# A change to a kernel

A Trainium2 kernel in raw Bass. Each change is traced through the code before it is run; then its result is given, and at the end why.

## The inputs

From the reference program:

~~~python
D_MODEL = 1024
BATCH = 1
SEQ = 512
DEPTH = 1
DEC_BATCH = 8
DEC_SEQ = 1
PAST_LEN = 2048
PAGE_SIZE = 128
D_MIX = 2 * D_MODEL
D_ATTN = D_MIX // 2
D_SSM = D_MIX - D_ATTN
MLA_HEADS = 8
QK_NOPE = 128
QK_ROPE = 64
V_HEAD = D_ATTN // MLA_HEADS
Q_RANK = 384
KV_RANK = 256
ROPE_THETA = 10000.0
SOFTMAX_SCALE = (QK_NOPE + QK_ROPE) ** -0.5
SSD_HEADDIM = 64
SSD_HEADS = D_SSM // SSD_HEADDIM
SSD_GROUPS = 2
HEADS_PER_GROUP = SSD_HEADS // SSD_GROUPS
D_STATE = 128
CONV_W = 4
CONV_DIM = D_SSM + 2 * SSD_GROUPS * D_STATE
CHUNK = 128
Q_BLOCK = 128
EPS = 1e-6
NEG_BIG = -1e30
SPLIT_POINTS = (Q_RANK,
                Q_RANK + KV_RANK,
                Q_RANK + KV_RANK + QK_ROPE,
                Q_RANK + KV_RANK + QK_ROPE + D_ATTN,
                Q_RANK + KV_RANK + QK_ROPE + D_ATTN + D_SSM,
                Q_RANK + KV_RANK + QK_ROPE + D_ATTN + D_SSM + CONV_DIM)
D_IN_PROJ = SPLIT_POINTS[-1] + SSD_HEADS
kernel_name = 'hymba_mla_ssd_decode_step'
~~~

The reference program's inputs, by name, type and shape:

~~~text
x_prompt: float32 [1, 512, 1024]
x_sample: float32 [8, 1, 1024]
cache_ckv: float32 [1, 160, 128, 256]
cache_krope: float32 [1, 160, 128, 64]
state_conv: float32 [1, 8, 3, 1536]
state_ssm: float32 [1, 8, 16, 64, 128]
page_table: int32 [8, 16]
norm_pre: float32 [1, 1024]
w_in: float32 [1, 1024, 4304]
q_a_norm: float32 [1, 384]
w_q_b: float32 [1, 384, 1536]
kv_a_norm: float32 [1, 256]
w_uk: float32 [1, 256, 8, 128]
w_uv: float32 [1, 256, 8, 128]
conv_w: float32 [1, 4, 1536]
conv_b: float32 [1, 1536]
dt_bias: float32 [1, 16]
a_log: float32 [1, 16]
d_skip: float32 [1, 16]
ssm_norm: float32 [1, 1024]
w_out: float32 [1, 2048, 1024]
norm_post: float32 [1, 1024]
~~~

## The kernel

This version passes the check below. Parts that the changes do not touch are left out, as marked.

~~~python
import concourse.bass as bass
from concourse import mybir
from contextlib import ExitStack
F = mybir.dt.float32
R = mybir.dt.float32r
I32 = mybir.dt.int32
ALU = mybir.AluOpType
ACT = mybir.ActivationFunctionType
AX = mybir.AxisListType
P = 128
D = 1024
NT, NB = 512, 8
TT = NT + NB
# ... lines 14 to 18 left out
CH, NCH = 128, 4
# ... lines 20 to 28 left out
ITEMS = ([("in", j) for j in range(10)] + [("qb", j) for j in range(6)] + [("in", j) for j in range(10, 34)]
         + [("out", h, m, k, 1 - k if h == 0 else k) for h in range(2) for m in range(8) for k in range(2)])
NIN = 40
UNIT0, _u = [], 0
for _it in ITEMS:
    UNIT0.append(_u)
    _u += {"in": 2, "qb": 4, "out": _it[3] if _it[0] == "out" else 0}[_it[0]]
UNIT0.append(_u)
NIN_UNITS = UNIT0[NIN]
# ... lines 38 to 45 left out
NORM_WIDTH = [D, QR, KVR, 512, 512, D]
SQ0 = [sum(NORM_TILES[:i]) for i in range(7)]
SUMS = [3, 2, 1, 0, 0, 12]
SUM0 = [sum(SUMS[:i]) for i in range(7)]
INV0 = [0, 2, 4, 6, 6, 6]
SHARE = 5
NOUT = 16
TOT0 = [0, 2, 4, 6, 6, 7]
RING = [("k", 0), ("k", 1)]
for _h in range(H):
# ... lines 56 to 67 stand in the diff
for _i, _it in enumerate(ITEMS[:NIN]):
    if _it[0] == "in" and TILES[_it[1]][0] in "zx":
        (ZT if TILES[_it[1]][0] == "z" else XI)[TILES[_it[1]][1]] = _i
TB = TT * 4
A_, B_, C_, D_, K_ = 0, 16 * TB, 32 * TB, 44 * TB, 56 * TB
F_ = K_ + 4 * TB
G_ = F_ + 24576
H_ = G_ + 36864
def build(nc, a):
    ctx = ExitStack()
    BASE = (nc.sbuf_base + 63) // 64 * 64
    def at(name, shape, dt, off):
        return nc.alloc_sbuf_tensor_at(name, shape, dt, offset=BASE + off).ap()
    def sem(name):
        return ctx.enter_context(nc.semaphore(name))
    xw_hi = at("xw_hi", [P, KD, TT], R, A_)
    xw_lo = at("xw_lo", [P, KD, TT], R, A_ + 8 * TB)
    xdt = at("xdt", [P, NCH, D], F, A_)
    st = at("st", [P, NCH, D], F, A_ + 16384)
    w_raw, w_hi, w_lo = [], [], []
    z = at("z", [P, 16, TT], F, B_)
    mix_hi = at("mix_hi", [P, 16, TT], R, B_)
    cosT = at("cosT", [P, TT], F, B_ + 4 * TB)
    sinT = at("sinT", [P, TT], F, B_ + 5 * TB)
    r_q = at("r_q", [P, TT], F, B_ + 6 * TB)
    r_kv = at("r_kv", [P, TT], F, B_ + 7 * TB)
    rot = at("rot", [P, 4, P], F, B_ + 8 * TB)
    dtw = at("dtw", [P, 6, 80], F, B_ + 9 * TB)
    sel = at("sel", [NB, GR, P], F, B_ + 10 * TB)
    cktok = at("cktok", [NB, KVR], F, B_ + 10 * TB + 1024)
    acT = at("acT", [64, P], F, B_ + 11 * TB)
    dsT = at("dsT", [32, NB], F, B_ + 11 * TB + 512)
    dsample = at("dsample", [NB, 32], F, B_ + 11 * TB + 544)
    aexp = at("aexp", [P, SH], F, B_ + 11 * TB + 704)
    w_ukT = at("w_ukT", [P, H, KVR], F, B_ + 12 * TB)
    xbc = at("xbc", [P, XT, TT], F, C_)
    sqa = at("sqa", [P, 4, TT], F, C_ + 6 * TB)
    first = at("first", [P, 6, TT], F, C_)
    qn_hi = at("qn_hi", [P, 3, TT], R, C_ + 6 * TB)
    qn_lo = at("qn_lo", [P, 3, TT], R, C_ + 9 * TB)
    mixlo_s = at("mixlo_s", [P, 8, TT], R, C_)
    bcs = [at(f"bcs{s}", [P, 4, NS], F, C_ + (8 + s) * TB) for s in range(2)]
    xraw = at("xraw", [P, KD, TT], F, D_)
    sqb = at("sqb", [P, 4, TT], F, D_ + 8 * TB)
    q = at("q", [P, XT, TT], F, D_)
    mixlo_a = at("mixlo_a", [P, 8, TT], R, D_)
    outp = ([at(f"outp{m}", [P, TT], F, D_ + (8 + m) * TB) for m in range(4)]
# ... lines 115 to 129 stand in the diff
    stS = at("stS", [P, XT, 3, NB], F, H_ + 5 * TB)
    cvs = at("cvs", [P, 2, XT, NB], F, H_ + 5 * TB + 1152)
    kn = at("kn", [P, 2, NT], F, G_ + 10240)
    pr = at("pr", [P, 2, 1280], F, G_)
    w_uv = [at(f"w_uv{s}", [P, 2, 512], F, G_ + 4096 * s) for s in range(2)]
    w_uk = at("w_uk", [P, 2, 2, NOPE], F, G_ + 14336)
    xres_g = at("xres_g", [P, 7, TT], F, G_)
    r_pre = at("r_pre", [P, TT], F, H_)
    xres_u = at("xres_u", [P, TT], F, H_ + TB)
    u = [at("u0", [P, TT], F, H_ + TB), at("u1", [P, TT], F, H_ + 2 * TB)]
    sq = [at("sq0", [P, TT], F, H_ + 3 * TB), at("sq1", [P, TT], F, H_ + 4 * TB)]
    xdte = [at("xdte0", [P, 512], F, H_ + 3 * TB), at("xdte1", [P, 512], F, H_ + 4 * TB)]
    sqs = at("sqs", [P, TT], F, H_ + 5 * TB)
    psm = at("psm", [P, 2, P], F, H_ + 3 * TB)
    ptb = at("ptb", [P, 2, P], F, H_ + 4 * TB)
    o_lat = at("o_lat", [P, KVR], F, H_ + 5 * TB)
    o = H_ + 6 * TB
    small = {}
    for name, shape in (("cm", [P, 5, P]), ("cols", [P, NCOL]), ("rows", [P, 2, SH]), ("qlp", [P, 2, NB, 32]),
# ... lines 149 to 163 left out
        if name == "olT":
            gacc = [at("gacc0", [P, NT], F, o), at("gacc1", [P, NT], F, H_ + 5 * TB)]
# ... lines 166 to 171 left out
    ident_r, mask_r = at("ident_r", [P, P], R, A_ + 32768), at("mask_r", [P, P], R, o)
# ... lines 173 to 175 left out
    cm, cols, rows, qlp, qrl, qru = (small[k] for k in ("cm", "cols", "rows", "qlp", "qrl", "qru"))
    ckbc, olT, xlast, dtt, nacum, toend, ealast = (small[k] for k in ("ckbc", "olT", "xlast", "dtt", "nacum", "toend", "ealast"))
    nmh, alpha, rs, lsum, epsc, nmx, rsum = (small[k] for k in ("nmh", "alpha", "rs", "lsum", "epsc", "nmx", "rsum"))
    rg = small["rg"]
    def col(c):
        return cols[:, c:c + 1]
    pm = ctx.enter_context(nc.psum_tensor("pm", [P, 4, 512], F))
    px = ctx.enter_context(nc.psum_tensor("px", [P, 4, 512], F))
    ac_dram = nc.dram_tensor("ac_dram", [NCH, SH, CH], F, kind="Internal").ap()
    ds_dram = nc.dram_tensor("ds_dram", [2, SH, NB], F, kind="Internal").ap()
# ... lines 186 to 192 stand in the diff
    s_out = sem("stored")
    s_acd, s_dsd, s_bcd = sem("acum_in_dram"), sem("dts_in_dram"), sem("bc_in_dram")
    s_dx, s_sts = sem("dx_loaded"), sem("conv_state_loaded")
    s_ea, s_bcs = [sem(f"ea_loaded{s}") for s in range(2)], [sem(f"bcs_loaded{s}") for s in range(2)]
    s_ssm, s_xr, s_cv = sem("final_state_stored"), sem("x_reloaded"), sem("conv_tail_stored")
    s_acb = [sem(f"acb_loaded{s}") for s in range(NDEC)]
    s_hl, s_hst = [sem(f"state_loaded{s}") for s in range(2)], [sem(f"state_stored{s}") for s in range(2)]
    a_mask, p_gt, a_gt, v_gr, a_gd, p_gb = (sem("mask_rounded"), sem("group_totals_full"),
                                                   sem("group_totals_rooted"), sem("group_factors_done"),
                                                   sem("group_diagonal_done"), sem("group_factors_spread"))
# ... lines 203 to 211 left out
    v_xlo, v_wlo, v_r, v_ev = sem("xw_lo_done"), sem("w_lo_done"), sem("norm_factor_done"), sem("projection_out")
# ... lines 213 to 217 left out
    v_cs, v_xdt, v_st, v_dm, v_y = sem("conv_sample_done"), sem("xdt_done"), sem("states_done"), sem("decay_cb_done"), sem("y_done")
# ... lines 219 to 224 left out
    g_acm, g_n, g_gate, g_order = sem("acum_masked"), sem("probs_normed"), sem("ssm_gated"), sem("pool_order")
    p_acc, p_half, p_ss, p_aux = sem("acc_full"), sem("out_first_half_used"), sem("square_totals"), sem("aux_full")
    p_sc, p_tr, p_pv, p_pn = sem("page_scored"), sem("prob_transposed"), sem("o_lat_transposed"), sem("page_values_done")
    v_upd = sem("o_lat_updated")
    v_scaled, g_scaled, g_fin = sem("out_scaled"), sem("last_out_scaled"), sem("last_out_done")
    p_tot, g_xe, v_gs, v_sn = sem("group_total"), sem("x_to_end_done"), sem("sample_gated"), sem("sample_normed")
    g_sqg, g_gm = sem("group_squares_added"), sem("ssm_normed")
    p_x, p_b, p_cb, p_st, p_y = sem("xs_transposed"), sem("b_transposed"), sem("cb_full"), sem("state_full"), sem("y_full")
    p_bct, p_v, p_os, p_ring = sem("bc_transposed"), sem("v_full"), sem("o_sample_full"), sem("ring_full")
    p_s, p_o = sem("s_full"), sem("o_full")
# ... lines 235 to 245 stand in the diff
        return [n for n, (item, k) in enumerate(SLOT) if item == i and r in (None, k // 8)]
    def sums(i, r):
        return [n for n, (item, k) in enumerate(VSLOT) if item == i and k // 8 == r]
    def poff(qb):
        return P * qb * (qb + 1) // 2
    def toff(kb):
        return 512 * kb - P * kb * (kb - 1) // 2
    block = ctx.enter_context(nc.Block())
    @block.sync
# ... lines 255 to 263 stand in the diff
            elif i >= 2:
                sp.wait_ge(v_wlo, i - 1)
            if it[0] == "in":
                sp.dma_start(w_raw[s], a["w_in"][it[1]]).then_inc(s_wl[s], 16)
            elif it[0] == "qb":
                sp.dma_start(w_raw[s][:, 0:768], a["w_qb"][it[1]]).then_inc(s_wl[s], 16)
            else:
                sp.dma_start(w_raw[s], a["w_out"][it[2], it[4]]).then_inc(s_wl[s], 16)
        def load_pages(n):
            g, p, s = n // NPAGE, n % NPAGE, n % 4
# ... lines 274 to 280 left out
        for k in range(4):
            sp.dma_start(xraw[:, 2 * k:2 * k + 2, :], a["xT"][:, 2 * k:2 * k + 2, :]).then_inc(s_x[k], 16)
            if k < 2:
                load_item(k)
# ... lines 285 to 291 left out
        for i in range(NIN):
            if i + 2 < NIN:
                load_item(i + 2)
# ... lines 295 to 298 left out
                sp.dma_start(ac_dram.rearrange("c h l -> (c h) l"), acT).then_inc(s_acd, 16)
                sp.dma_start(ds_dram.rearrange("k h b -> (k h) b"), dsT).then_inc(s_dsd, 16)
                sp.wait_ge(s_pt, 16)
            for n in steps(i + 1):
                load_pages(n)
        def load_dxs():
            for k in range(2):
                for hh in range(2):
                    sp.dma_start(dxs[64 * hh:64 * hh + 64, k, :, :],
                                 ds_dram[k].rearrange("(t u) b -> u t b", u=2)[hh].partition_broadcast(64)).then_inc(s_dx, 16)
# ... lines 309 to 315 stand in the diff
                sp.wait_ge(v_y, t - 1)
            for hh in range(2):
                sp.dma_start(ea[64 * hh:64 * hh + 64, t % 2, :].rearrange("p (c l) -> p c l", c=NCH - 1),
                             ac_dram[1:NCH, 2 * t + hh, :].partition_broadcast(64)).then_inc(s_ea[t % 2], 16)
        def load_uk(h):
            if h >= 2:
                sp.wait_ge(p_ring, RING_AT["k", h - 2] + 1)
            sp.dma_start(w_uk[:, h % 2], a["w_uk"][:, h]).then_inc(s_ukl[h % 2], 16)
        def load_state(b):
            if b >= 2:
# ... lines 326 to 339 left out
        sp.wait_ge(p_pn, 29)
        for k in range(2):
            sp.dma_start(w_uv[k], a["w_uv"][k]).then_inc(s_kv[k], 16)
        sp.wait_ge(p_pn, 2 * NPAGE)
        load_uk(0)
        load_uk(1)
        load_acb(0)
        load_acb(1)
        sp.wait_ge(p_pv, 2)
        sp.dma_start(stS, a["conv_state"]).then_inc(s_sts, 16)
# ... lines 350 to 355 stand in the diff
        load_state(0)
        sp.wait_ge(a_bct, 1)
        sp.dma_start(bc_dram, u[1][0:32, 0:P]).then_inc(s_bcd, 16)
        sp.wait_ge(s_bcd, 16)
# ... lines 360 to 365 stand in the diff
        sp.wait_ge(v_ck, 2)
        sp.dma_start(a["o_ckv"], ckv).then_inc(s_out, 16)
        sp.wait_ge(v_aux, X_CK)
        sp.dma_start(a["o_kr"], krz[0][0:ROPE, :]).then_inc(s_out, 16)
        sp.dma_start(a["o_xlast"], xlast).then_inc(s_out, 16)
        sp.wait_ge(p_st, 2 * NCH)
        load_state(1)
        load_uk(2)
        load_uk(3)
        sp.wait_ge(v_st, 2 * NCH)
# ... lines 376 to 383 stand in the diff
                store_state(b)
# ... lines 385 to 406 stand in the diff
        for i in range(NIN + 18, NIN + 26):
            load_item(i)
        def store_out(h, m):
            if m < SHARE:
                sp.wait_ge(v_fin, SHARE * h + m + 1)
            else:
                sp.wait_ge(g_fin, (8 - SHARE) * h + m - SHARE + 1)
            sp.dma_start(a["o_y"][:, m, halves[h]], outp[m][:, halves[h]]).then_inc(s_out, 16)
        for i in range(NIN + 26, len(ITEMS)):
            load_item(i)
        for h in range(2):
            for m in (0, 1, 5, 2, 3, 6, 4, 7):
                store_out(h, m)
        sp.wait_ge(s_ssm, 16)
        sp.wait_ge(s_cv, 16)
        for k in range(2):
            sp.wait_ge(s_hst[k], 16 * NB // 2)
        sp.wait_ge(s_out, 16 * 19)
    @block.scalar
    def _(act):
# ... lines 427 to 437 stand in the diff
            elif i >= 2:
                act.wait_ge(p_acc, UNIT0[i - 1])
            act.activation(w_hi[s][:, 0:n], w_raw[s][:, 0:n], ACT.Copy).then_inc(a_whi, 1)
        def square(inst, j, src):
            n, width = SQ0[inst] + j, NT if inst in (3, 4) else TT
            if inst == 0:
                act.activation((sqa, sqb)[j // 4][:, j % 4, :], src, ACT.Square).then_inc(a_sq, 1)
                return
            if inst in (3, 4):
                t = n - SQ0[3]
                act.wait_ge(p_st, 2 * NCH)
# ... lines 449 to 455 left out
        def out_square(j):
# ... lines 457 to 461 left out
            elif h:
                act.wait_ge(p_ss, 7)
            act.activation(sq[(SQ0[5] + j) % 2][:, halves[h]], pm[:, UNIT0[NIN + 2 * j] % 4, 0:HALF], ACT.Square).then_inc(a_sq, 1)
# ... lines 465 to 472 left out
        def group_root(g):
            act.wait_ge(p_gt, g + 1)
            act.activation(rg, px[:, 3, 4 * g:4 * g + 4], ACT.Sqrt, bias=epsc, scale=1.0 / NORM_WIDTH[3 + g]).then_inc(a_gt, 1)
        def group_diagonal(g):
            act.wait_ge(v_gr, g + 1)
            if g:
                act.wait_ge(p_gb, g)
            for c in range(NCH):
                act.activation(rdiag[:, P * c:P * c + P], cm[:, M_ID, :], ACT.Copy, scale=rg[:, c:c + 1]).then_inc(a_gd, 1)
        def group_copy(g):
            act.wait_ge(p_gb, g + 1)
            act.activation((r_pre, sqs)[g][:, 0:NT], pm[:, 0, :], ACT.Copy).then_inc(a_gb, 1)
        def tap(t):
            act.wait_ge(v_ev, UNIT0[XI[t]] + 2)
# ... lines 487 to 493 left out
        def silu_z(t):
            act.wait_ge(v_ev, UNIT0[ZT[t]] + 2)
# ... lines 496 to 501 left out
        def sample_exp(n):
            g, p = n // NPAGE, n % NPAGE
            act.wait_ge(v_smx, n + 1)
            act.activation(alpha[:, n:n + 1], nmh[:, g, p:p + 1], ACT.Exp, bias=nmh[:, g, p + 1:p + 2], scale=-1.0)\
# ... lines 506 to 508 left out
            act.activation(psm[:, n % 2, :], px[:, n % 2, 0:P], ACT.Exp, bias=nmh[:, g, p + 1:p + 2],
# ... lines 510 to 516 left out
        def first_hi(i):
            act.wait_ge(s_wl[i], 16)
            for part in range(2):
                c = slice(512 * part, 512 * part + 512)
                act.activation(w_hi[i][:, c], w_raw[i][:, c], ACT.Copy).then_inc(a_whi, 1)
# ... lines 522 to 533 left out
        for i in range(NIN):
# ... lines 535 to 538 left out
            if i + 2 < NIN:
                hi(i + 2)
# ... lines 541 to 556 left out
            if i == 10:
                act.wait_ge(v_dt, 1)
                act.activation(dtw[:, 3, :], dtw[:, 2, :], ACT.Exp).then_inc(a_dt, 1)
                act.wait_ge(s_rows, 16)
                act.activation(aexp, rows[:, 1, :], ACT.Exp).then_inc(a_dt, 1)
            if i == 12:
                act.wait_ge(v_dt, 4)
                act.activation(dtw[:, 3, 0:64], dtw[:, 1, 0:64], ACT.Exp).then_inc(a_dt, 1)
                act.activation(ealast, dtw[:, 2, 0:64], ACT.Exp).then_inc(a_dt, 1)
# ... lines 566 to 571 left out
                        if k >= 0:
                            silu_x(k)
                if i == XI[1] + t + 1:
                    for k in (t - 1, t):
                        if k < XT:
                            tap(k)
            if i in (ZT[7] + 1, ZT[11] + 1):
                for t in range(4, 8) if i == ZT[7] + 1 else range(8, 12):
                    silu_z(t)
        copy_ptb(NSTEP - 1)
# ... lines 582 to 588 stand in the diff
            act.wait_ge(s_hl[b % 2], 16 * (b // 2 + 1))
            for t in range(4 * (n % 2), 4 * (n % 2) + 4):
                act.activation(hring[b % 2][:, t, :], hring[b % 2][:, t, :], ACT.Copy, scale=dxs[:, 1, t, b:b + 1]).then_inc(a_h, 1)
        def gated_square(t):
            act.wait_ge(g_gate, t + 1)
            square(3 + t // 4, t % 4, xbc[:, t, 0:NT])
        def exp_ea(t):
            act.wait_ge(s_ea[t % 2], 32 * (t // 2 + 1))
            act.activation(ea[:, t % 2, :], ea[:, t % 2, :], ACT.Exp).then_inc(a_ea, 1)
        def copy_v(n):
# ... lines 599 to 605 left out
        def exps(h, b):
# ... lines 607 to 611 left out
            act.activation(pr[:, h % 2, i0:i0 + n], px[:, n_ % 3, 0:n], ACT.Exp, bias=nmx[:, k:k + 1], accum_out=rsum[:, k:k + 1])\
# ... lines 613 to 625 left out
        act.wait_ge(p_acc, NIN_UNITS)
# ... lines 627 to 633 left out
        for g in range(2):
            act.wait_ge(p_cb, g + 1)
            act.activation(cbt[:, g, :], px[:, 2 + g, :], ACT.Copy).then_inc(a_cp, 1)
        for t in range(12, 16):
            silu_z(t)
        act.wait_ge(v_cs, 1)
        act.activation(xbc[:, 0:8, NT:TT], cvs[:, 0, 0:8], ACT.Silu).then_inc(a_cvs, 1)
        act.activation(cvs[:, 1], cvs[:, 0], ACT.Silu).then_inc(a_cvs, 1)
        for n in range(8):
            copy_v(n)
            if n == 4:
                act.wait_ge(p_bct, 1)
# ... lines 646 to 653 stand in the diff
        copy_k(1)
        for s in range(-1, H):
            h = s + 1
            for b in range(4):
                if h < H:
                    exps(h, b)
                if s >= 0 and b >= 2:
                    copy_pt(s, b - 2)
# ... lines 662 to 708 stand in the diff
            if i == NIN + 4:
                act.wait_ge(p_tot, 1)
                act.activation(r_pre[:, 0:GR * NB], px[:, 0, 0:GR * NB], ACT.Sqrt, bias=epsc, scale=1.0 / 512).then_inc(a_rt, 1)
            if i == NIN + 6:
                act.wait_ge(v_sn, 1)
                act.activation(mix_hi[:, 8:16, NT:TT], gs, ACT.Copy).then_inc(a_mhi, 1)
            if i == NIN + NOUT + 3:
                out_root(0)
        out_root(1)
    @block.vector
    def _(dve):
# ... lines 720 to 724 left out
        def lo(i):
            s, n = slot(i), 768 if ITEMS[i][0] == "qb" else 1024
            dve.wait_ge(a_whi, i + 3)
            dve.tensor_tensor(w_lo[s][:, 0:n], w_raw[s][:, 0:n], w_hi[s][:, 0:n].bitcast(F), ALU.subtract)\
               .then_inc(v_wlo, 1)
        def evac(i):
            it = ITEMS[i]
            for r in range(UNIT0[i + 1] - UNIT0[i]):
# ... lines 733 to 737 left out
                n, h = UNIT0[i] + r, r % 2
                dve.wait_ge(p_acc, n + 1)
# ... lines 740 to 817 left out
        def first_lo(i):
            for part in range(2):
                c = slice(512 * part, 512 * part + 512)
                dve.wait_ge(a_whi, 2 * i + part + 1)
                last = dve.tensor_tensor(w_lo[i][:, c], w_raw[i][:, c], w_hi[i][:, c].bitcast(F), ALU.subtract)
                last.then_inc(v_wpart, 1)
            dve.wait_ge(v_wpart, 2 * i + 2)
            dve.nop().then_inc(v_wlo, 1)
# ... lines 826 to 839 left out
        for i in range(NIN):
            evac(i)
            if i + 2 < NIN:
                lo(i + 2)
# ... lines 844 to 866 left out
            if i == 10:
# ... lines 868 to 870 left out
                bias4 = rows[:, 0:1, :].to_broadcast([P, NCH, SH])
                link(dve.tensor_tensor(dtw[:, 0, 0:64].rearrange("p (c h) -> p c h", c=NCH),
                                       px[:, 0, 0:64].rearrange("p (c h) -> p c h", c=NCH), bias4, ALU.add))
# ... lines 874 to 953 left out
            c, g = n // 2, n % 2
            cs = slice(512 * g, 512 * g + 512)
            if c:
                link(dve.tensor_tensor(wide(u[0][:, 0:512]), wide(st[:, c - 1, cs]), head_wide(ealast, c, g), ALU.mult))
            dve.wait_ge(p_st, n + 1)
            if c:
                dve.tensor_tensor(st[:, c, cs], u[0][:, 0:512], px[:, n % 2, :], ALU.add).then_inc(v_st, 1)
            else:
                dve.tensor_copy(st[:, c, cs], px[:, n % 2, :]).then_inc(v_st, 1)
            dve.wait_ge(v_st, n + 1)
# ... lines 964 to 970 stand in the diff
            link(dve.scalar_tensor_tensor(xbc[:, t, 0:NT], xbc[:, t, 0:NT], col(C_D + t), px[:, 3, :], ALU.mult, ALU.add))
            link(dve.tensor_tensor(yt[:, CH:NT], pm[:, 0, CH:NT], ea[:, t % 2, :], ALU.mult))
            dve.tensor_tensor(xbc[:, t, CH:NT], xbc[:, t, CH:NT], yt[:, CH:NT], ALU.add).then_inc(v_y, 1)
        def dots(n):
            b, g = n // 2, n % 2
            dve.wait_ge(g_h, n + 1)
            for t in range(4 * g, 4 * g + 4):
                if n or t:
                    dve.wait_ge(v_dot, 8 * b + t)
# ... lines 980 to 1009 left out
        def gated(h):
            b = u[h % 2]
            if h == 1:
                dve.wait_ge(s_bcd, 16)
            link(dve.tensor_copy(b[:, NT:TT], z[:, h, NT:TT]))
            dve.wait_ge(p_o, 4 * h + 4)
            dve.tensor_tensor(b[:, 0:NT], pm[:, 3, :], z[:, h, 0:NT], ALU.mult).then_inc(v_mix, 1)
# ... lines 1017 to 1023 left out
        def group_inverse(g):
            dve.wait_ge(a_gt, g + 1)
            dve.reciprocal(rg, rg).then_inc(v_gr, 1)
        for n in range(2 * NCH):
# ... lines 1028 to 1035 left out
        state(2 * NCH - 1)
        for h in range(4):
            head(h)
# ... lines 1039 to 1042 left out
        for s in range(-1, H):
            h = s + 1
            for b in range(4):
                if h < H:
                    row_max(h, b)
                if b == 0 and 1 <= s <= 4:
                    y_pair(2 * s - 1)
                if h < H and b >= 2:
                    inverse_sum(h, b - 2)
            if h < H:
                inverse_sum(h, 2)
# ... lines 1054 to 1064 stand in the diff
                mix_low(s - 1)
            if s <= 3:
# ... lines 1067 to 1080 stand in the diff
        mix_low(H - 1)
        def finish(h, m):
            x = outp[m][:, halves[h]]
            dve.wait_ge(v_ev, NIN_UNITS + 8 * h + m + 1)
            dve.tensor_tensor(x, x, r_pre[:, halves[h]], ALU.mult).then_inc(v_scaled, 1)
        def residual(h, m):
# ... lines 1087 to 1096 stand in the diff
            if kk == 1:
                dve.wait_ge(a_sq, SQ0[5] + 8 * h + m + 1)
                dve.tensor_scalar(outp[m][:, halves[h]], pm[:, UNIT0[i] % 4, 0:HALF], col(C_PN + m), None, ALU.mult)\
                    .then_inc(v_ev, 1)
            if i == NIN + 5:
                sample_norm()
            if i == NIN + NOUT + 4:
                inverse(5, r_pre, (0,))
                dve.wait_ge(s_xr, 32)
            done = i - NIN - NOUT - 5
# ... lines 1107 to 1116 left out
    def _(pool):
# ... lines 1118 to 1136 left out
                pool.tensor_tensor(sqs, first_in, sq[(SQ0[inst] + j + 1) % 2], ALU.add).then_inc(g_sq, 1)
        for j in range(3):
            pool.wait_ge(a_sq, j + 2)
            if j:
                pool.wait_ge(g_sq, j)
            pool.tensor_tensor(sqs, sqa[:, 0, :] if j == 0 else sqs, sqa[:, j + 1, :], ALU.add).then_inc(g_sq, 1)
        for inst in range(1, 3):
            total(inst)
        for t in range(XT):
            pool.wait_ge(v_ev, UNIT0[XI[t]] + 2)
# ... lines 1147 to 1153 stand in the diff
            pool.wait_ge(v_xdt, n + 1)
            if n >= 2:
                pool.wait_ge(p_st, n - 1)
            pool.tensor_tensor(xdte[n % 2].rearrange("p (h e) -> p h e", e=HD),
# ... lines 1158 to 1165 stand in the diff
            k = 4 * (h % 2) + b
            pool.tensor_scalar(x, x, rsum[:, k:k + 1], 0.0, ALU.mult, ALU.add).then_inc(g_n, 1)
        def gate(t):
            pool.wait_ge(v_y, t + 1)
            pool.wait_ge(a_zs, 16)
            pool.tensor_tensor(xbc[:, t, 0:NT], xbc[:, t, 0:NT], z[:, 8 + t, 0:NT], ALU.mult).then_inc(g_gate, 1)
        def add_square(t):
            if t % 4 == 0:
                return
            pool.wait_ge(a_sq, SQ0[3] + t + 1)
# ... lines 1176 to 1180 left out
        def group_scale(t):
            pool.wait_ge(a_gb, t // 4 + 1)
            pool.tensor_tensor(xbc[:, t, 0:NT], xbc[:, t, 0:NT], (r_pre, sqs)[t // 4][:, 0:NT], ALU.mult).then_inc(g_gm, 1)
# ... lines 1184 to 1195 left out
            x = hring[b % 2][:, 4 * g:4 * g + 4, :]
            pool.tensor_tensor(x, x, xb, ALU.add).then_inc(g_h, 1)
        for s in range(-1, H):
            h = s + 1
            for b in range(4):
                if h < H:
                    norm(h, b)
                if b == 1 and 1 <= s <= 4:
                    gate(2 * s - 1)
            if s < 0:
# ... lines 1206 to 1228 stand in the diff
            if j == 0:
                pool.wait_ge(p_ss, 6)
            pool.wait_ge(g_sq, SUM0[5] + 6 * h + j)
            pool.tensor_tensor(sqs[:, hs], sq[SQ0[5] % 2][:, hs] if j == 0 else sqs[:, hs],
                               sq[(SQ0[5] + j + 1) % 2][:, hs], ALU.add).then_inc(g_sq, 1)
        def out_finish(h, m):
            x, n = outp[m][:, halves[h]], (8 - SHARE) * h + m - SHARE
            if m == SHARE:
                pool.wait_ge(s_xr, 32)
                pool.wait_ge(v_r, INV0[5] + h + 1)
# ... lines 1239 to 1253 left out
    def _(pe):
# ... lines 1255 to 1258 left out
        def project(i):
            it, s = ITEMS[i], i % 2
            place = {SLOT[n][1]: n for n in steps(i)}
            pe.wait_ge(v_wlo, i + 1)
            if i == 10:
                pe.wait_ge(v_qlo, 3)
            for r in range(UNIT0[i + 1] - UNIT0[i]):
                n, h = UNIT0[i] + r, r % 2
# ... lines 1267 to 1270 left out
                for k in range(nk):
                    c = slice(P * k, P * k + P) if it[0] == "in" else slice(P * (3 * (r // 2) + k), P * (3 * (r // 2) + k + 1))
                    last = three(pm[:, n % 4, 0:HALF], w_lo[s][:, c], w_hi[s][:, c], xl[:, k, halves[h]],
                                 xh[:, k, halves[h]], k == 0, k == nk - 1)
                    if k == nk - 1:
                        last.then_inc(p_acc, 1)
# ... lines 1277 to 1287 left out
        def first_two():
            for i, ks in ((0, range(4)), (1, range(4)), (0, (4, 5)), (1, (4, 5)), (0, (6, 7)), (1, (6, 7))):
                for k in ks:
# ... lines 1291 to 1294 left out
                    for h in range(2):
                        last = three(pm[:, 2 * i + h, 0:HALF], w_lo[i][:, c], w_hi[i][:, c], xw_lo[:, k, halves[h]],
                                     xw_hi[:, k, halves[h]], k == 0, k == KD - 1)
                        if k == KD - 1:
                            last.then_inc(p_acc, 1)
# ... lines 1300 to 1351 left out
        def extras(i):
# ... lines 1353 to 1363 left out
            if i == 10:
                pe.wait_ge(v_aux, X_KR)
                for c in range(NCH):
                    pe.transpose(px[:, 0, SH * c:SH * c + SH], first[0:SH, 5, CH * c:CH * c + CH], cm[0:SH, M_ID, 0:SH])
# ... lines 1368 to 1384 left out
            if i in (15, 16):
                for r in (2 * (i - 15), 2 * (i - 15) + 1):
                    pe.wait_ge(v_ev, UNIT0[14 + r // 2] + 2 * (r % 2) + 2)
# ... lines 1388 to 1421 left out
        for k in range(2):
            for c in range(2 * k, 2 * k + 2):
                for g in range(2):
                    last = pe.transpose(px[:, k, 256 * (c % 2) + P * g:256 * (c % 2) + P * g + P],
                                        xbc[:, 8 + g, CH * c:CH * c + CH], cm[:, M_ID, :])
            last.then_inc(p_b, 1)
        pe.wait_ge(v_ol, 4)
        for g in range(2):
            for c in range(NCH):
                cs = slice(CH * c, CH * c + CH)
                last = pe.matmul(px[:, 2 + g, cs], xbc[:, 8 + g, cs], xbc[:, 10 + g, cs], start=True, stop=True)
            last.then_inc(p_cb, 1)
        def xs_t(n):
# ... lines 1435 to 1438 left out
            for k in range(4):
                last = pe.transpose(pm[:, n % 2, P * k:P * k + P], xbc[:, 4 * g + k, CH * c:CH * c + CH], cm[:, M_ID, :])
# ... lines 1441 to 1450 left out
            pe.wait_ge(s_kv[k], 16)
            if n >= 2:
                pe.wait_ge(a_v, n - 1)
            for r in range(2):
                last = pe.matmul(pm[:, 2 + n % 2, :], ckv[:, r, P * c:P * c + P], w_uv[k][:, r, :], start=r == 0, stop=r == 1)
            last.then_inc(p_v, 1)
        def y_pair(t):
            g = t // 4
            pe.wait_ge(v_dm, 2 * t + 2)
            pe.wait_ge(v_st, 2 * NCH)
# ... lines 1461 to 1471 stand in the diff
            last.then_inc(p_y, 1)
        def ring_bank(use):
            n = RING_AT[use]
            if n >= 2:
# ... lines 1476 to 1487 stand in the diff
            pe.matmul(pm[:, 0, :], cm[:, M_ONE, :], rdiag, start=True, stop=True).then_inc(p_gb, 1)
        def keys(h):
            out = ring_bank(("k", h))
            pe.wait_ge(s_ukl[h % 2], 16 * (h // 2 + 1))
            for r in range(2):
                last = pe.matmul(out, w_uk[:, h % 2, r, :], ckv[:, r, 0:NT], start=r == 0, stop=r == 1)
            last.then_inc(p_ring, 1)
        def scores(h):
            pe.wait_ge(a_ring, RING_AT["k", h] + 1)
            for b in range(4):
# ... lines 1498 to 1520 left out
        for n in range(2 * NCH):
            values_up(n)
            state(n)
            if n + 2 < 2 * NCH:
# ... lines 1525 to 1529 left out
        pe.wait_ge(v_xdt, 2 * NCH)
# ... lines 1531 to 1537 left out
                                 olT[:, r, :, :].rearrange("p g (j k) -> p (g j) k", j=4)[:, :, h],
                                 start=r == 0, stop=r == 1)
        last.then_inc(p_os, 1)
        pe.wait_ge(v_st, 2 * NCH)
        pe.wait_ge(a_mask, 2)
        scores(0)
        pe.wait_ge(v_os, 1)
        pe.wait_ge(a_v, 8)
        for h in range(H):
            if h + 1 < H:
# ... lines 1548 to 1555 stand in the diff
            if h < 4:
                y_pair(2 * h)
# ... lines 1558 to 1565 stand in the diff
                y_pair(2 * h + 1)
        for i in range(NIN, len(ITEMS)):
            s, (_, h, m, kk, k2) = slot(i), ITEMS[i]
            n = UNIT0[i]
            pe.wait_ge(v_wlo, i + 1)
            if kk == 0 and n >= NIN_UNITS + 4:
                pe.wait_ge(v_ev, n - 3)
            if (h, m, kk) == (1, 0, 1):
                pe.wait_ge(v_mlo, 17)
            xl = (mixlo_a, mixlo_s)[k2]
            for k in range(8):
# ... lines 1577 to 1579 left out
                last = three(pm[:, n % 4, 0:HALF], w_lo[s][:, c], w_hi[s][:, c], xl[:, k, halves[h]],
                             mix_hi[:, 8 * k2 + k, halves[h]], kk == 0 and k == 0, kk == 1 and k == 7)
            last.then_inc(p_acc if kk == 1 else p_half, 1)
# ... lines 1583 to 1676 left out
~~~

## The check

Each version is built for the chip and then run in the instruction-level simulator with its race detector on. The run must end, and the outputs must be finite and agree with the reference within bounds. A version can fail by a data race, a semaphore race, a deadlock, NaN or inf, wrong values, a read of memory that it has not written, or a refusal by the build. The simulator fills memory that was never written with NaN and refuses most reads of bytes that still belong to an earlier tile. The race detector takes semaphore waits and drains, with what follows from them, as order. Queue order serves between TensorE's matmuls and transposes, except in the row-tile case below; on another engine it does not order a compute instruction's write after an earlier compute instruction's read, whatever the distance. It also counts as data races, when nothing orders them, two engines on one PSUM bank and 32-partition quadrant, reads included; two matmuls from different row tiles of one tiling mode into one bank and quadrant; and two Pool instructions in which different Q7 cores both read or both write the same 16 partitions, the cores being counted from each operand's start partition. A wait on an engine's compute instruction covers its earlier compute instructions. Most reads of SBUF or PSUM bytes last written under another tensor's name are refused, padding included.

## Change 1, to the kernel above

~~~diff
--- before.py
+++ after.py
@@ -56,12 +56,13 @@
     RING += [("t", _h, 0), ("t", _h, 1)] + ([("k", _h + 2)] if _h + 2 < H else []) + [("t", _h, 2), ("t", _h, 3)]
 RING_AT = {use: n for n, use in enumerate(RING)}
 FIRST_NEEDS = {(NIN, 0): 13, (NIN, 6): 14, (NIN, 7): 15, (NIN + 1, 7): 16}
-GROUP_SCALE = {5: (0, 1, 2), 6: (3, 4, 5), 7: (6, 7)}
-SSM_HIGH = {6: (0, 1, 2), 7: (3, 4, 5), 8: (6, 7)}
-SSM_LOW = {6: (0, 1), 7: (2, 3, 4), 8: (5, 6, 7)}
-NDEC = 4
-QUADS = {-1: (0, 1), 0: (2, 3, 4), 1: (5,), 2: (6,), 3: (7,), 4: (8, 9), 5: (10, 11), 6: (12, 13), 7: (14, 15)}
-STORES = {0: 0, 1: 1, 2: 2, 4: 3, 5: 4, 6: 5, 7: 6}
+GROUP_SCALE = {4: (0, 1, 2, 3), 6: (4, 5), 7: (6, 7)}
+SSM_HIGH = {5: (0, 1, 2), 6: (3,), 7: (4, 5, 6), 8: (7,)}
+SSM_LOW = {5: (0,), 6: (1, 2, 3), 7: (4,), 8: (5, 6, 7)}
+GROUP_AT = {3: 0, 5: 1}
+NDEC = 6
+QUADS = {-1: (0, 1), 0: (2, 3), 1: (4,), 2: (5,), 3: (6,), 4: (7, 8), 5: (9, 10, 11), 6: (12, 13), 7: (14, 15)}
+STORES = {0: 0, 1: 1, 3: 2, 4: 3, 5: 4, 6: 5, 7: 6}
 (X_KR, X_DT, X_AC, X_ACT, X_CK, X_RQ, X_QL, X_SELF) = (1, 2, 3, 4, 5, 6, 10, 11)
 ZT = {}
 XI = {}
@@ -115,15 +116,16 @@
             + [at(f"outp{m}", [P, TT], F, K_ + (m - 4) * TB) for m in range(4, 8)])
     ckv = at("ckv", [P, 2, TT], F, K_)
     krz = [at("krz0", [P, TT], F, K_ + 2 * TB), at("krz1", [P, TT], F, K_ + 3 * TB)]
-    for s, o in ((0, F_), (1, F_ + 4096), (2, A_), (3, A_ + 4096)):
+    for s, o, step in ((0, F_, 8192), (1, F_ + 4096, 8192), (2, A_, 4096), (3, A_ + 12288, 4096), (4, A_ + 24576, 4096)):
         w_raw.append(at(f"w_raw{s}", [P, 1024], F, o))
-        w_hi.append(at(f"w_hi{s}", [P, 1024], R, o + 8192))
-        w_lo.append(at(f"w_lo{s}", [P, 1024], R, o + 16384))
+        w_hi.append(at(f"w_hi{s}", [P, 1024], R, o + step))
+        w_lo.append(at(f"w_lo{s}", [P, 1024], R, o + 2 * step if s < 4 else C_ + 10 * TB))
     v = at("v", [P, NCH, H * VH], F, F_)
     pt = at("pt", [P, 1280], F, F_ + 16384)
     ea = at("ea", [P, 2, NT - CH], F, F_ + 21504)
     page = at("page", [P, 4, 4, 576], F, G_)
-    dec = at("dec", [P, NDEC, NT], F, G_ + 24576)
+    dec = ([at(f"dec{k}", [P, NT], F, G_ + 24576 + 2048 * k) for k in range(4)]
+           + [at("dec4", [P, NT], F, H_), at("dec5", [P, NT], F, H_ + 5 * TB)])
     cbt = at("cbt", [P, GR, NT], F, G_ + 16384)
     btok = at("btok", [P, NCH, GR, NS], F, G_ + 20480)
     hring = [at("hring0", [P, 8, NS], F, G_ + 32768), at("hring1", [P, 8, NS], F, G_ + 20480)]
@@ -186,7 +188,7 @@
     bc_dram = nc.dram_tensor("bc_dram", [4 * NB, NS], F, kind="Internal").ap()
     s_const = sem("const_loaded")
     s_x = [sem(f"x_loaded{k}") for k in range(4)]
-    s_wl = [sem(f"w_loaded{s}") for s in range(4)]
+    s_wl = [sem(f"w_loaded{s}") for s in range(5)]
     s_uk = sem("w_ukT_loaded")
     s_pt = sem("page_table_loaded")
     s_pl = [sem(f"page_loaded{s}") for s in range(4)]
@@ -235,11 +237,11 @@
     s_cols, s_rot, s_rows = sem("cols_loaded"), sem("rotations_loaded"), sem("rows_loaded")
     halves = [slice(0, HALF), slice(HALF, TT)]
     def slot(i):
-        return i % 2 if i < NIN else (i - NIN + 2) % 4
+        return i % 2 if i < NIN else (i - NIN + 2) % 5
     def loaded(i):
         if i < NIN:
             return 16 * (i // 2 + 1)
-        return 16 * ((i - NIN) // 4 + 1 + (NIN // 2 if slot(i) < 2 else 0))
+        return 16 * ((i - NIN) // 5 + 1 + (NIN // 2 if slot(i) < 2 else 0))
     def bank(use):
         return 1 + RING_AT[use] % 2
     def steps(i, r=None):
@@ -255,9 +257,9 @@
     def _(sp):
         def load_item(i):
             it, s = ITEMS[i], slot(i)
-            if i >= NIN + 4:
-                sp.wait_ge(v_wlo, i - 3)
-            elif i >= NIN + 2:
+            if i >= NIN + 5:
+                sp.wait_ge(v_wlo, i - 4)
+            elif i >= NIN + 3:
                 sp.wait_ge(p_o, 4 * H)
             elif i >= NIN:
                 sp.wait_ge(p_y, 8)
@@ -309,7 +311,7 @@
         def load_acb(h):
             if h >= NDEC:
                 sp.wait_ge(p_y, (h - NDEC) // 2 + 1)
-            sp.dma_start(dec[:, h % NDEC, :].rearrange("p (c l) -> p c l", c=NCH),
+            sp.dma_start(dec[h % NDEC].rearrange("p (c l) -> p c l", c=NCH),
                          ac_dram[:, h, :].partition_broadcast(P)).then_inc(s_acb[h % NDEC], 16)
         def load_ea(t):
             if t >= 2:
@@ -350,6 +352,7 @@
         load_dxs()
         load_acb(2)
         load_acb(3)
+        load_acb(4)
         sp.wait_ge(p_acc, NIN_UNITS)
         load_ea(0)
         load_ea(1)
@@ -360,6 +363,7 @@
         sp.wait_ge(p_cb, 2)
         sp.wait_ge(v_cs, 1)
         sp.wait_ge(g_last, XT)
+        load_acb(5)
         load_bcs(0)
         load_bcs(1)
         sp.dma_start(a["o_tail"], a["conv_tail"]).then_inc(s_cv, 16)
@@ -376,8 +380,8 @@
         sp.dma_start(a["o_ssm"], st[:, NCH - 1, :]).then_inc(s_ssm, 16)
         for s in range(H):
             if s < 3:
-                load_acb(4 * s + 4)
-                load_acb(4 * s + 5)
+                load_acb(4 * s + 6)
+                load_acb(4 * s + 7)
                 load_ea(2 * s + 2)
             if s in STORES:
                 b = STORES[s]
@@ -385,22 +389,23 @@
                 if b + 2 < NB:
                     load_state(b + 2)
                     load_bcs(b + 2)
+            if s < 2:
+                load_acb(4 * s + 8)
+                load_acb(4 * s + 9)
             if s < 3:
-                load_acb(4 * s + 6)
-                load_acb(4 * s + 7)
                 load_ea(2 * s + 3)
             if s + 4 < H:
                 load_uk(s + 4)
             if s == 4:
                 sp.wait_ge(s_ssm, 16)
-                load_item(NIN)
-                load_item(NIN + 1)
+                for i in range(NIN, NIN + 3):
+                    load_item(i)
         store_state(NB - 1)
         sp.wait_ge(s_out, 48)
-        load_item(NIN + 2)
         load_item(NIN + 3)
+        load_item(NIN + 4)
         sp.dma_start(xres_g, a["xT"][:, 0:7]).then_inc(s_xr, 16)
-        for i in range(NIN + 4, NIN + 18):
+        for i in range(NIN + 5, NIN + 18):
             load_item(i)
         sp.wait_ge(v_mlo, 16)
         sp.dma_start(xres_u, a["xT"][:, 7]).then_inc(s_xr, 16)
@@ -427,11 +432,11 @@
         def hi(i):
             s, n = slot(i), 768 if ITEMS[i][0] == "qb" else 1024
             act.wait_ge(s_wl[s], loaded(i))
-            if i >= NIN + 4 and ITEMS[i - 4][3] == 0:
-                act.wait_ge(p_half, (i - 4 - NIN) // 2 + 1)
-            elif i >= NIN + 4:
-                act.wait_ge(p_acc, UNIT0[i - 3])
-            elif i >= NIN + 2:
+            if i >= NIN + 5 and ITEMS[i - 5][3] == 0:
+                act.wait_ge(p_half, (i - 5 - NIN) // 2 + 1)
+            elif i >= NIN + 5:
+                act.wait_ge(p_acc, UNIT0[i - 4])
+            elif i >= NIN + 3:
                 act.wait_ge(p_o, 4 * H)
             elif i >= NIN:
                 act.wait_ge(p_y, 8)
@@ -582,7 +587,7 @@
         def decays(h):
             act.wait_ge(g_acm, h + 1)
             for c in range(NCH):
-                act.activation(dec[:, h % NDEC, CH * c:CH * c + CH], dec[:, h % NDEC, CH * c:CH * c + CH], ACT.Exp,
+                act.activation(dec[h % NDEC][:, CH * c:CH * c + CH], dec[h % NDEC][:, CH * c:CH * c + CH], ACT.Exp,
                                bias=nacum[:, SH * c + h:SH * c + h + 1]).then_inc(a_dec, 1)
         def state_decay(n):
             b = n // 2
@@ -646,8 +651,8 @@
                 act.activation(u[1][0:32, 0:P], px[0:32, 3, 0:P], ACT.Copy).then_inc(a_bct, 1)
                 act.wait_ge(s_dx, 64)
                 act.activation(dxs[:, 1], dxs[:, 1], ACT.Exp).then_inc(a_dx, 1)
-            if n >= 4:
-                decays(n - 4)
+            if n >= 2:
+                decays(n - 2)
         exp_ea(0)
         exp_ea(1)
         copy_k(0)
@@ -662,47 +667,46 @@
                 if b == 1 and 1 <= s <= 4:
                     gated_square(2 * s - 2)
                 if b == 1 and 1 <= s <= 3:
-                    decays(4 * s)
+                    decays(4 * s + 2)
+                    exp_ea(2 * s + 1)
                 if b == 2 and 1 <= s <= 3:
-                    decays(4 * s + 1)
+                    decays(4 * s + 3)
             if s < 0:
                 for n in QUADS[s]:
                     state_decay(n)
                 continue
             state_decay(QUADS[s][0])
-            if s in (5, 6):
-                group_root(s - 5)
+            if s in GROUP_AT:
+                group_root(GROUP_AT[s])
+            if s - 1 in GROUP_AT:
+                group_diagonal(GROUP_AT[s - 1])
             if s + 2 < H:
                 copy_k(s + 2)
-            if 1 <= s <= 3:
-                exp_ea(2 * s)
             if s:
                 mix_high(s - 1)
             copy_pt(s, 2)
-            if s in (5, 6):
-                group_diagonal(s - 5)
             copy_pt(s, 3)
-            if s in (5, 6):
-                group_copy(s - 5)
-            if 1 <= s <= 3:
-                decays(4 * s + 2)
-                exp_ea(2 * s + 1)
-                decays(4 * s + 3)
+            if s - 1 in GROUP_AT:
+                group_copy(GROUP_AT[s - 1])
             if 1 <= s <= 4:
                 gated_square(2 * s - 1)
+            if s <= 2:
+                exp_ea(2 * s + 2)
+                decays(4 * s + 4)
+                decays(4 * s + 5)
             for n in QUADS[s][1:]:
                 state_decay(n)
+            if 5 <= s:
+                hi(NIN + s - 5)
             for t in SSM_HIGH.get(s, ()):
                 ssm_high(t)
-            if s in (5, 6):
-                hi(NIN + s - 5)
         for t in SSM_HIGH[8]:
             ssm_high(t)
         mix_high(H - 1)
-        hi(NIN + 2)
+        hi(NIN + 3)
         for i in range(NIN, len(ITEMS)):
-            if i + 3 < len(ITEMS):
-                hi(i + 3)
+            if i + 4 < len(ITEMS):
+                hi(i + 4)
             if ITEMS[i][3] == 1:
                 act.wait_ge(p_acc, UNIT0[i + 1])
                 out_square((i - NIN) // 2)
@@ -964,7 +968,7 @@
         def head(h):
             dve.wait_ge(a_dec, NCH * (h + 1))
             dve.wait_ge(a_cp, 4)
-            dve.tensor_tensor(dec[:, h % NDEC, :], dec[:, h % NDEC, :], cbt[:, h // 8, :], ALU.mult).then_inc(v_dm, 1)
+            dve.tensor_tensor(dec[h % NDEC], dec[h % NDEC], cbt[:, h // 8, :], ALU.mult).then_inc(v_dm, 1)
         def y_pair(t):
             dve.wait_ge(p_y, t + 1)
             dve.wait_ge(a_ea, t + 1)
@@ -1054,11 +1058,11 @@
                 inverse_sum(h, 3)
             if s < 0:
                 continue
+            if s - 1 in GROUP_AT:
+                group_inverse(GROUP_AT[s - 1])
             if 1 <= s <= 3:
-                head(4 * s)
-                head(4 * s + 1)
-            if s in (5, 6):
-                group_inverse(s - 5)
+                head(4 * s + 2)
+                head(4 * s + 3)
             for n in QUADS[s - 1][-1:] if s else QUADS[-1]:
                 dots(n)
             if s:
@@ -1067,14 +1071,14 @@
                 y_pair(2 * s)
             for t in SSM_LOW.get(s, ()):
                 ssm_low(t)
-            if 1 <= s <= 3:
-                head(4 * s + 2)
-                head(4 * s + 3)
-            gated(s)
             for n in QUADS[s][:-1]:
                 dots(n)
-            if s in (6, 7):
-                lo(NIN + s - 6)
+            if s <= 2:
+                head(4 * s + 4)
+                head(4 * s + 5)
+            gated(s)
+            if 5 <= s:
+                lo(NIN + s - 5)
         dots(2 * NB - 1)
         for t in SSM_LOW[8]:
             ssm_low(t)
@@ -1087,10 +1091,10 @@
             x = outp[m][:, halves[h]]
             dve.wait_ge(v_scaled, SHARE * h + m + 1)
             dve.tensor_tensor(x, x, (xres_g[:, m] if m < 7 else xres_u)[:, halves[h]], ALU.add).then_inc(v_fin, 1)
-        lo(NIN + 2)
+        lo(NIN + 3)
         for i in range(NIN, len(ITEMS)):
-            if i + 3 < len(ITEMS):
-                lo(i + 3)
+            if i + 4 < len(ITEMS):
+                lo(i + 4)
             _, h, m, kk, _ = ITEMS[i]
             if i == NIN + 2:
                 sample_gate()
@@ -1147,7 +1151,7 @@
             pool.tensor_copy(xlast[:, t, :], xbc[:, t, NT - 3:TT]).then_inc(g_last, 1)
         def masked(h):
             pool.wait_ge(s_acb[h % NDEC], 16 * (h // NDEC + 1))
-            x = dec[:, h % NDEC, :].rearrange("p (c l) -> p c l", c=NCH)
+            x = dec[h % NDEC].rearrange("p (c l) -> p c l", c=NCH)
             pool.tensor_tensor(x, x, cm[:, M_ML:M_ML + 1, :].to_broadcast([P, NCH, CH]), ALU.add).then_inc(g_acm, 1)
         for n in range(2 * NCH):
             c, g = n // 2, n % 2
@@ -1158,8 +1162,8 @@
                                xdt[:, c, 512 * g:512 * g + 512].rearrange("p (h e) -> p h e", e=HD),
                                toend[:, SH * c + 8 * g:SH * c + 8 * g + 8].unsqueeze(2).to_broadcast([P, 8, HD]),
                                ALU.mult).then_inc(g_xe, 1)
-            if 4 <= n:
-                masked(n - 4)
+            if 2 <= n:
+                masked(n - 2)
         def norm(h, b):
             pool.wait_ge(v_rs, 4 * h + b + 1)
             x = pr[:, h % 2, poff(b):poff(b) + P * (b + 1)]
@@ -1206,23 +1210,23 @@
                 for n in QUADS[s]:
                     state_update(n)
                 continue
+            if 1 <= s <= 2:
+                masked(4 * s + 4)
+                masked(4 * s + 5)
             state_update(QUADS[s][0])
-            if 1 <= s <= 3:
-                masked(4 * s + 2)
-                masked(4 * s + 3)
             if 1 <= s <= 4:
                 add_square(2 * s - 2)
-            for t in GROUP_SCALE.get(s, ()):
-                group_scale(t)
             for n in QUADS[s][1:]:
                 state_update(n)
             if s <= 3:
                 gate(2 * s)
+            if s <= 2:
+                masked(4 * s + 6)
+                masked(4 * s + 7)
             if 1 <= s <= 4:
                 add_square(2 * s - 1)
-            if s <= 2:
-                masked(4 * s + 4)
-                masked(4 * s + 5)
+            for t in GROUP_SCALE.get(s, ()):
+                group_scale(t)
         def out_add(h, j):
             hs = halves[h]
             pool.wait_ge(a_sq, SQ0[5] + 8 * h + j + 2)
@@ -1461,11 +1465,13 @@
             pe.wait_ge(v_xdt, 2 * NCH)
             if t:
                 pe.wait_ge(v_y, t)
+            if t == 6:
+                pe.wait_ge(a_gt, 1)
             for c in range(NCH):
                 for hh in range(2):
                     h = 2 * t + hh
                     pe.matmul(px[64 * hh:64 * hh + 64, 3, CH * c:CH * c + CH], xdt[:, c, HD * h:HD * h + HD],
-                              dec[:, h % NDEC, CH * c:CH * c + CH], start=True, stop=True)
+                              dec[h % NDEC][:, CH * c:CH * c + CH], start=True, stop=True)
             for c in range(1, NCH):
                 last = pe.matmul(pm[:, 0, CH * c:CH * c + CH], st[:, c - 1, P * t:P * t + P],
                                  xbc[:, 10 + g, CH * c:CH * c + CH], start=True, stop=True)
@@ -1476,12 +1482,13 @@
                 pe.wait_ge(a_ring, n - 1)
             return pm[:, 1 + n % 2, :]
         def group_totals(g):
-            pe.wait_ge(v_y, 8)
+            pe.wait_ge(v_y, (6, 8)[g])
             pe.wait_ge(g_sqg, 3 * g + 3)
             for c in range(NCH):
                 last = pe.matmul(px[:, 3, 4 * g + c:4 * g + c + 1], gacc[g][:, P * c:P * c + P], cm[:, M_ONE, 0:1], start=True, stop=True)
             last.then_inc(p_gt, 1)
         def group_spread(g):
+            pe.wait_ge(v_y, 8)
             pe.wait_ge(a_gd, NCH * (g + 1))
             if g:
                 pe.wait_ge(a_gb, g)
@@ -1548,8 +1555,10 @@
                 scores(h + 1)
             probs_t(h, 0)
             probs_t(h, 1)
-            if h in (5, 6):
-                group_totals(h - 5)
+            if h in GROUP_AT:
+                group_totals(GROUP_AT[h])
+            if h - 1 in GROUP_AT:
+                group_spread(GROUP_AT[h - 1])
             if h + 2 < H:
                 keys(h + 2)
             outs(h, 0)
@@ -1558,8 +1567,6 @@
             probs_t(h, 2)
             outs(h, 1)
             probs_t(h, 3)
-            if h in (5, 6):
-                group_spread(h - 5)
             outs(h, 2)
             outs(h, 3)
             if h < 4:
~~~

### Trace

1. Hunks in order.
- Tables: `GROUP_SCALE`, `SSM_HIGH`, `SSM_LOW`, new `GROUP_AT`, `NDEC` 4→6, `QUADS`, `STORES`.
- Buffers: five weight slots; slots 2–4 in A_, w_lo of slot 4 at C_+10·TB; `dec` becomes six tensors, `dec4` at H_ and `dec5` at H_+5·TB.
- `s_wl` gets five semaphores; `slot` and `loaded` go modulo 5.
- SP: `load_item` waits, `load_acb` order (4 and 5 early, then 6 to 15), three items at s=4.
- ACT: `hi` waits, `decays` placement, `exp_ea`, group steps, `hi(i + 4)`.
- DVE: `head` placement, group inverse, `lo` three in the loop and `lo(i + 4)`.
- Pool: `masked` from n=2, new positions, group scaling later.
- PE: `y_pair(6)` waits `a_gt`, group totals and spread move; banks px 3 and pm 0.

2. Weight slots. Item NIN has slot 2, NIN+1 slot 3, NIN+2 slot 4, NIN+3 slot 0, NIN+4 slot 1, NIN+5 slot 2. `loaded(NIN)` is 16, `loaded(NIN+3)` is 16·(0+1+20)=336 after 20 earlier loads of slot 0, `loaded(NIN+5)` is 32. These agree with the loads issued. Does slot reuse wait far enough? `load_item(NIN+5)` waits `v_wlo` ≥ NIN+1, the lo of item NIN. `hi(NIN+5)` waits `p_half` ≥ 1, item NIN's use. `hi(NIN+6)` waits `p_acc` ≥ UNIT0[NIN+2], item NIN+1's use. Closed.

3. Space under slots 2–4. Slot 2 covers A_..+12288, slot 3 +12288..+24576, slot 4 raw +24576..+28672 and hi +28672..+32768; `ident_r` starts at +32768. The hi part lies on `st[:, 3]`, which the `o_ssm` store reads; SP waits `s_ssm` ≥ 16 before `load_item(NIN)`, and `hi(NIN+2)` waits for that later load. The lo part has 4096 bytes in the 4160 of xbc tiles 10 and 11. Their last printed PE readers are the `y_pair` matmuls; `hi` waits `p_y` ≥ 8 and `lo` waits for `a_whi`. Closed on the printed lines.

4. `load_acb` and its slots. Loads are 0–4, 5, then s=0: 6,7,8,9; s=1: 10,11,12,13; s=2: 14,15. Each head is loaded once. Head 6 waits `p_y` ≥ 1, head 10 waits ≥ 3, head 15 waits ≥ 5, each naming the pair that read that slot. Does `dec5` land on a live `cvs`? `load_acb(5)` stands after `sp.wait_ge(a_bct, 1)`, and ACT issues that copy after both Silu reads of `cvs`. ACT itself waits `p_bct` first. Any further reader of `cvs` is in lines left out; no finding is drawn there.

5. Pool's `masked`. In the state loop n=2..7 gives heads 0..5. At s=0 the last call pair is `masked(4 * s + 6)`, 7, giving 6 and 7. s=1 gives 8, 9, then 10, 11. s=2 gives 12, 13, 14, 15. Every head once, `g_acm` ends at 16. Closed.

6. DVE's `head`. The prologue gives 0..3. s=0 gives `head(4)`, `head(5)`. s=1 gives 6, 7, then 8, 9; s=2 gives 10, 11, 12, 13; s=3 gives 14, 15. Every head once. Closed.

7. ACT's `decays`, the same count. The loop `for n in range(8)` with `if n >= 2: decays(n - 2)` gives 0, 1, 2, 3, 4, 5. At s=0 the branch `if s <= 2:` runs `exp_ea(2)`, `decays(4 * s + 4)` = `decays(4)` and `decays(5)`. s=1 gives 6, 7 (at b=1), then 8, 9; s=2 gives 10, 11, 12, 13; s=3 gives 14, 15. Heads 4 and 5 are therefore done twice. Does the `continue` for s<0 or any guard exclude s=0? No: only s=-1 leaves early. `exp_ea` itself counts right: 0, 1, then 2, 3, 4, 5, 6, 7.

8. What the second pass touches. `decays(4)` waits only `g_acm` ≥ 5, long met, then reads and writes `dec[4]` in place with Exp and bias. The first pass has already brought `a_dec` to 4·6=24. DVE's `head(4)` waits `a_dec` ≥ 20 and `a_cp` ≥ 4 and does `tensor_tensor(dec[4], dec[4], cbt...)`. So its wait is met by the first pass and orders nothing against the second.

9. Does some other chain order the two? Toward ACT: just before it, `exp_ea(2)` waits for `load_ea(2)`, which waits `v_y` ≥ 1. DVE's `y_pair(0)` gives that, and it stands before `head(4)` in DVE's s=0 body, so `head(4)` is not covered. Toward DVE: `dots(2)` just before `head(4)` needs `g_h` ≥ 3, hence `state_decay(2)`, which is the first ACT step of s=0, well before the second `decays(4)`. The printed waits give no edge either way. The Trainium skill's overview says the engines run in parallel and synchronise only through semaphores, so ACT and DVE can both be on `dec4`.

10. Downstream. PE's `y_pair(2)` reads `dec[4]` after `v_dm` ≥ 6, with no wait on the second pass either. The eight extra `a_dec` increments also run ahead of the heads: `head(6)` waits 28, reached by the second `decays(4)`, before `decays(6)` has run. So `dec[0]` for head 6 is multiplied by DVE while ACT has yet to exponentiate it; later heads keep the same two-head lead. Values would be wrong as well, since heads 4 and 5 get Exp applied twice.

11. Group steps. `group_totals(0)` at h=3 waits `v_y` ≥ 6 and writes px bank 3; `y_pair(6)` then waits `a_gt` ≥ 1 before overwriting it. `group_spread(0)` at h=4 waits `v_y` ≥ 8 before writing pm bank 0. `group_copy(0)` writes `r_pre` over `dec4` at s=4, after pair 5 has been read. `add_square(5)` writes `gacc1` over `dec5` only after the square behind gate 5, which waits `v_y` ≥ 6. Closed.

12. States. b=2 has n=4, 5 at s=1, 2 and is stored at s=3; b=3 has n=6 at s=3 and n=7 at s=4 and is stored at s=4. `load_state(4)` at s=3 precedes `state_decay(8)` at s=4. No cycle appears in the printed order.

13. Weighing. The slots, loads, masks and group moves hold on the printed lines. The duplicated `decays(4)` and `decays(5)` at s=0 leave ACT's in-place Exp and DVE's in-place multiply on the same bytes of `dec4` and `dec5` unordered, on every schedule. Wrong values would follow, but the race detector should meet the unordered accesses first. The forecast is a data race on `dec4`.

Verdict before the run: it fails with a data race (chance of passing: 3 in 100).

### Result

The version failed with a data race.

~~~text
RaceCondition: Single-core race (core 0)
READ(dec4_114) without proper synchronization with prior op WRITE(dec4_114) which is DVE instruction #469, but this READ is only synchronized with DVE instructions through #460.
Prior Instruction I-3664 : DVE TensorTensor wait:S[b_cb_copied]>=4 out=[dt.float32@dec4_114_set:[[512, 128], [1, 512]]] in=[dt.float32@dec4_114_set:[[512, 128], [1, 512]], dt.float32@cbt_116_set:[[1024, 128], [1, 512]]] op=AluOpType.mult  update:S[decay_cb_done]++1
Current Instruction I-2078 : ACT Activation wait:S[acum_masked]>=5 out=[dt.float32@dec4_114_set:[[512, 128], [1, 128]]] in=[dt.float32@dec4_114_set:[[512, 128], [1, 128]], dt.float32@nacum_161_set+4:[[64, 128], [1, 1]], 1, 0] func=ActivationFunctionType.Exp  update:S[decay_done]++1
~~~

## Trying a fix

Steps 7 to 9 found it: I-2078 is the second `decays(4)`, its wait on 5 masks long met; I-3664, DVE #469, is `head(4)`, past the covered #460. Each head needs one Exp. Dropping the pair at s=0 keeps the six-head prologue that Pool's early masks feed.

~~~diff
--- before.py
+++ after.py
@@ -693,4 +693,5 @@
             if s <= 2:
                 exp_ea(2 * s + 2)
+            if 1 <= s <= 2:
                 decays(4 * s + 4)
                 decays(4 * s + 5)
~~~

Heads 0 to 5 now come from the prologue, 6 to 9 from s=1, 10 to 13 from s=2, 14 and 15 from s=3. `a_dec` ends at 64, so each `head` wait names its own Exp again. `exp_ea(2)` stays at s=0, as `y_pair(2)` needs it. The removed calls fed no other wait. The remaining risk is a later fault hidden so far, chiefly the earlier group steps over buffers placed in left-out lines. Chance of passing: 77 in 100.

The patched version passed the check.

The pass confirms that dropping the second pass removes the reported race and uncovers no other; the patched version was not run on a chip. The patch cures the fault and gives up nothing: the six-head prologue stays. "The removed calls fed no other wait" is false: in the failing version their eight `a_dec` increments brought the count to 32, which met `head(6)`'s wait for 28. No other printed place needs mending.

## Why change 1 failed

The rule is the check's: semaphore waits and drains make order, with what follows from them, and a wait whose count the first pass has already met orders nothing against the second pass. Before the change ACT ran each head's `decays` once and in head order, so `NCH * (h + 1)` named that head's own Exp. The Trainium skill's overview calls unsynced concurrent access to the same memory a real hazard, so a chip could be harmed too.

The trace in hindsight. The forecast was right. Step 7 decided it by counting `decays` separately from `head` and `masked`; steps 8 and 9 showed the missing order. Step 7 misplaces one call: at s=1 `decays(6)` runs at b=1, but `decays(7)` runs at b=2; its list of heads is unaffected.

Two statements in step 10 are false. The first is "with no wait on the second pass either". Before `y_pair(2)`, PE runs `keys(3)`, whose ring index is 9, so `ring_bank` waits `a_ring` ≥ 8. Use 7 is `("t", 1, 0)`, copied at s=1 after the duplicate pass. The body of `copy_pt` is left out, so its increment is inferred.

The second is that DVE multiplies `dec[0]` for head 6 before ACT has exponentiated it. The count of 28 recounts right, but DVE runs `inverse_sum(2, 3)` before `head(6)`. That likely needs the `rsum` of `exps(2, 3)`, which ACT issues after `decays(6)` and `decays(7)`; the body of `inverse_sum` is left out, so its wait is inferred. The first head that the early count exposes is `head(8)`: its wait for 36 is met by `decays(6)`, and no printed wait orders it after `decays(8)`. The patched version does not have that early count.

Step 9 rests partly on the left-out body of `state_update`. It also calls `state_decay(2)` the first ACT step of s=0, but the `exps` calls of the `b` loop and two `copy_pt` calls come before it; it still precedes the second `decays(4)`. The pass settles the doubt about `cvs` left open in step 4, for the simulator only.

To carry over. When calls on a per-head buffer are redistributed between a prologue and a loop, list the heads each engine handles, engine by engine. A duplicated call on the producer can leave its own access unordered and can let later count-based waits pass early, unless another wait orders them.
